# A change to a kernel

A Trainium2 kernel in raw Bass. Each change is traced through the code before it is run; then its result is given, and at the end why.

## The inputs

From the reference program:

~~~python
D_MODEL = 1024
BATCH = 1
SEQ = 1024
DEPTH = 2
GRID_W = 64
CTX_LEN = 256
N_MIXERS = 4
EPS = 1e-6
ROPE_THETA = 10000.0
BLOCK = 128
N_FOURIER_GROUPS = 4
FOURIER_GROUP = D_MODEL // N_FOURIER_GROUPS
CONV_WIDTH = 3
MLA_HEADS = 16
MLA_Q_RANK = 256
MLA_KV_RANK = 128
MLA_NOPE = 128
MLA_ROPE = 64
MLA_V = 128
MLA_SCALE = (MLA_NOPE + MLA_ROPE) ** -0.5
GQA_Q_HEADS = 16
GQA_KV_HEADS = 4
GQA_GROUP = GQA_Q_HEADS // GQA_KV_HEADS
GQA_HEAD_DIM = 64
GQA_SCALE = GQA_HEAD_DIM ** -0.5
WINDOW = 128
N_EXPERTS = 16
N_EXPERT_GROUPS = 4
EXPERTS_PER_GROUP = N_EXPERTS // N_EXPERT_GROUPS
TOP_K = 2
EXPERT_FF = 256
N_FOURIER_LAYERS = (DEPTH + 3) // N_MIXERS
N_CONV_LAYERS = (DEPTH + 2) // N_MIXERS
N_MLA_LAYERS = (DEPTH + 1) // N_MIXERS
N_GQA_LAYERS = DEPTH // N_MIXERS
kernel_name = "hybrid_interleaved_diffusion_backbone"
~~~

The reference program's inputs, by name, type and shape:

~~~text
x: float32 [1, 1024, 1024]
c: float32 [1, 1024]
ctx: float32 [1, 256, 1024]
c_ctx: float32 [1024]
w_ada: float32 [2, 1024, 6144]
b_ada: float32 [2, 6144]
norm_mix: float32 [2, 1024]
norm_ffn: float32 [2, 1024]
fourier_w_out: float32 [1, 1024, 1024]
conv_w_in: float32 [1, 1024, 3072]
conv_w: float32 [1, 3, 1024]
conv_w_out: float32 [1, 1024, 1024]
mla_w_in: float32 [0, 1024, 448]
mla_q_norm: float32 [0, 256]
mla_kv_norm: float32 [0, 128]
mla_w_uq: float32 [0, 256, 3072]
mla_w_ukv: float32 [0, 128, 4096]
mla_q_gain: float32 [0, 192]
mla_k_gain: float32 [0, 192]
mla_w_out: float32 [0, 2048, 1024]
gqa_w_in: float32 [0, 1024, 1536]
gqa_q_gain: float32 [0, 64]
gqa_k_gain: float32 [0, 64]
gqa_sink: float32 [0, 16]
gqa_w_out: float32 [0, 1024, 1024]
router_w: float32 [1024, 16]
router_bias: float32 [16]
moe_w_gate: float32 [2, 16, 1024, 256]
moe_w_up: float32 [2, 16, 1024, 256]
moe_w_down: float32 [2, 16, 256, 1024]
~~~

## The kernel

This version passes the check below. Parts that the changes do not touch are left out, as marked.

~~~python
import numpy as np
from contextlib import ExitStack
import concourse.bass as bass
from concourse import mybir
P = 128
SEQ, D = 1024, 1024
NT = SEQ // P
NC = D // P
BANK = 512
GROUPS, GROUP = 4, 256
EXPERTS, EGROUPS, PER_GROUP, TOP = 16, 4, 4, 2
FF = 256
PAIRS = SEQ * TOP
MAX_SLOTS = (PAIRS + EXPERTS * (P - 1)) // P
# ... lines 15 to 18 left out
TILES = [(1, 2), (257, 2), (513, 2), (769, 2), (2, 4), (514, 4), (4, 8), (0, 8)]
# ... lines 20 to 22 left out
def dft_tables():
    n = np.arange(512)[:, None]
    def pos(rows, k):
        a = 2 * np.pi * ((n[:rows] * k[None, :]) % SEQ) / SEQ
        t = np.concatenate([np.cos(a), np.sin(a)], 1) / np.sqrt(SEQ * GROUP)
        return t.reshape(rows // P, P, -1).transpose(1, 0, 2).reshape(P, -1)
    j = np.arange(256)
    parts = [pos(512, 2 * j + 1), pos(256, 4 * j[:128] + 2), pos(128, 8 * j[:128] + 4), pos(128, 8 * j[:128])]
    d = np.arange(P)[:, None]
    for parity in range(2):
        a = 2 * np.pi * ((d * (2 * j[None, :128] + parity)) % GROUP) / GROUP
# ... lines 34 to 41 stand in the diff
    t[:, C_IDENT:C_IDENT + P] = np.eye(P)
    t[:, C_ONES:C_ONES + P] = 1
    t[:, C_LOWER:C_LOWER + P] = i[:, None] < i[None, :]
    t[:, C_ROW:C_ROW + P] = i
    t[:, C_PRIO:C_PRIO + PER_GROUP] = PER_GROUP - np.arange(PER_GROUP)
# ... lines 47 to 53 stand in the diff
             router_w, router_bias, moe_w_gate, moe_w_up, moe_w_down, tables, constants, out):
    f32, f32r, i32, u32 = mybir.dt.float32, mybir.dt.float32r, mybir.dt.int32, mybir.dt.uint32
    ALU, ACT, X_AXIS = mybir.AluOpType, mybir.ActivationFunctionType, mybir.AxisListType.X
    top = ExitStack()
    ds = bass.ds
    def sem(name):
        return top.enter_context(nc.semaphore(name))
# ... lines 61 to 65 left out
    class Region:
        def __init__(self, start):
            self.at = start
        def put(self, name, shape, dt=f32):
            t = nc.alloc_sbuf_tensor_at(name, shape, dt, offset=self.at)
            self.at += (width(shape) + 31) // 32 * 32
            return t
    x_rows, out_rows = x[0], out[0]
# ... lines 74 to 76 left out
    X = keep.put("X", [P, NT, D])
# ... lines 78 to 80 left out
    K = keep.put("K", [P, N_CONST])
    ident, ones, lower = (K[:, a:a + P] for a in (C_IDENT, C_ONES, C_LOWER))
    RW = keep.put("RW", [P, NC, EXPERTS])
# ... lines 84 to 86 left out
    SC = keep.put("SC", [P, NC])
    NM = keep.put("NM", [P, 2, NC])
    AC = keep.put("AC", [P, 3, NC])
    SHS = keep.put("SHS", [P, 2, GROUPS])
    SS, VAR, SD, RS, RT = (keep.put(n, [P, NT]) for n in ("SS", "VAR", "SD", "RS", "RT"))
    TOKI = keep.put("TOKI", [P, MAX_SLOTS], u32)
    WOF = keep.put("WOF", [P, MAX_SLOTS])
    SEID = keep.put("SEID", [P, MAX_SLOTS + 1], i32)
    POSI = keep.put("POSI", [P, TOP, NT], u32)
    SQ = keep.put("SQ", [P, D])
    ada_at = keep.at
    ACC = keep.put("ACC", [P, ADA])
    WA = [keep.put(f"WA{i}", [P, NC, ADA_BLOCK]) for i in range(2)]
    fourier_at = keep.at
    phase = keep.at
# ... lines 102 to 114 left out
    EF = [r.put(f"EF{i}", [P, 2, 2, N_FREQ]) for i in range(2)]
# ... lines 116 to 120 left out
    FT = Region(fourier_at).put("FT", [P, NC, SEQ])
    WF = Region(fold_at).put("WF", [P, NC, D])
    VS = Region(ada_at - width(SQ.shape)).put("VS", [P, 2, N_FOLD])
    ST = Region(ada_at - width(SQ.shape)).put("ST", [EXPERTS, SEQ])
    r = Region(phase)
    WGU = [r.put(f"WGU{i}", [P, NC, 2 * FF]) for i in range(2)]
    WD = [r.put(f"WD{i}", [P, FF // P, D]) for i in range(2)]
    XG = [r.put(f"XG{i}", [P, D]) for i in range(2)]
    XT = [r.put(f"XT{i}", [P, NC, P]) for i in range(2)]
    YO = [r.put(f"YO{i}", [P, D]) for i in range(2)]
    HE = [r.put(f"HE{i}", [P, FF]) for i in range(2)]
    HET = [r.put(f"HET{i}", [P, FF // P, P]) for i in range(2)]
    SG = r.put("SG", [P, FF])
    NF0 = Region(tables_at).put("NF0", [P, D])
    r = Region(ada_at)
    H = [r.put(f"H{i}", [P, D]) for i in range(4)]
    HTM = [r.put(f"HTM{i}", [P, NC, P]) for i in range(2)]
    r = Region(phase)
    SMALL = r.put("SMALL", [P, 24, NT, EXPERTS])
    TINY = r.put("TINY", [P, 24, 40])
# ... lines 141 to 147 stand in the diff
    zt_at = r.at
    ZT = r.put("ZT", [P, NC, SEQ])
    u_at = r.at
    U = r.put("U", [P, SEQ + 2])
    assert r.at <= base + width(arena.shape) - 32, (r.at - base, width(arena.shape))
    NF = Region(u_at).put("NF", [P, D])
    rows_at = base + width(X.shape) + 2 * width(XS[0].shape)
    r = Region(rows_at)
    WINL = [r.put(f"WINL{i}", [P, NC, P], f32r) for i in range(2)]
    WINH = [r.put(f"WINH{i}", [P, NC, P], f32r) for i in range(2)]
    r = Region(rows_at)
    WINR = [r.put(f"WINR{i}", [P, NC, P]) for i in range(2)]
# ... lines 160 to 162 left out
    HTF = [r.put(f"HTF{i}", [P, SEQ]) for i in range(2)]
# ... lines 164 to 167 left out
    r = Region(phase)
    WOL, WOH = r.put("WOL", [P, NC, D], f32r), r.put("WOH", [P, NC, D], f32r)
    r = Region(ada_at + width(ACC.shape))
    ZH = [r.put(f"ZH{i}", [P, NC, P], f32r) for i in range(2)]
    ZL = [r.put(f"ZL{i}", [P, NC, P], f32r) for i in range(2)]
    PS = top.enter_context(nc.psum_tensor("PS", [P, 8, BANK], f32))
# ... lines 174 to 180 stand in the diff
    wf_in = [sem(f"wf_in{i}") for i in range(GROUPS)]
    wout_in = [sem(f"wout_in{i}") for i in range(4)]
    x_in = [sem(f"x_in{i}") for i in range(4)]
    res_in = [sem(f"res_in{i}") for i in range(NT)]
    wa_in = [sem(f"wa_in{i}") for i in range(4)]
    win_in = [sem(f"win_in{i}") for i in range(2)]
    h_stored = [sem(f"h_stored{i}") for i in range(4)]
# ... lines 188 to 204 stand in the diff
    PAIR_LOOPS = (MAX_SLOTS - 3) // 2
    PARTS = (1, 2, 0)
    NORMS = ((0, 1, 2, 3), (4, 5), (6,), (7,))
    ADA_MIXER = 2 * D // ADA_BLOCK
    ADA_EARLY = ADA_MIXER // 4
    ADA_LOADS = ADA_EARLY + (N_ADA - ADA_MIXER) // 2
    WA_ALL = [WA[0][:], WA[1][:], WAE[:, 0], WAE[:, 1]]
    ALWAYS = PAIRS // P // 2
    SLOTS_OF = [(MAX_SLOTS + 1) // 2, MAX_SLOTS // 2]
    def ada_columns(layer, b):
        return w_ada[layer].rearrange("(p k) n -> p k n", k=NC)[:, :, ds(b * ADA_BLOCK, ADA_BLOCK)]
# ... lines 216 to 227 stand in the diff
    def _(sp):
        sp.dma_start(K[:], constants).then_inc(consts_in, 16)
# ... lines 230 to 234 left out
        for b in range(ADA_MIXER):
            if b >= 4:
                sp.wait_ge(wa_used, b - 3)
            load_ada(sp, 0, b, b % 4)
        for par in range(2):
            sp.wait_ge(wa_used, ADA_MIXER - 3 + par)
            load_ada(sp, 0, ADA_MIXER + par, par)
        with sp.Fori(ADA_MIXER // 2 + 1, N_ADA // 2) as i:
# ... lines 243 to 250 stand in the diff
            for j, w in enumerate((moe_w_gate, moe_w_up)):
                src = w[layer].rearrange("e d f -> (e d) f")[ds(e * D, D), :].rearrange("(c p) f -> p c f", p=P)
                sp.dma_start(WGU[par][:, :, j * FF:(j + 1) * FF], src).then_inc(wgu_in[par], 16)
# ... lines 254 to 261 stand in the diff
            e1 = expert_of(s + 1) if load1 else None
            if load2:
                sp.wait_ge(gu_mm, s + (b + 1))
                load_gate_up(layer, e2, par)
            if load1:
# ... lines 267 to 282 stand in the diff
            slot(layer, 0, 0, first=True)
            def pair(i):
                for k in range(2):
                    slot(layer, 2 * i + (1 + k), 1 - k)
            def skip_pair(i):
                for par in range(2):
                    n = layer * SLOTS_OF[par]
                    sp.wait_ge(wgu_in[par], i * 32 + (2 - par + n) * 32)
# ... lines 291 to 298 stand in the diff
                with sp.Else():
                    skip_pair(i)
            if layer == 0:
                with sp.Fori(0, ADA_MIXER // 2) as i:
                    for k in range(2):
                        slot(layer, 2 * i + (1 + k), 1 - k)
                        sp.wait_ge(wa_used, 2 * i + (N_ADA + k - 1))
                        load_ada(sp, 1, 2 * i + k, k)
            with sp.Fori(0 if layer else ADA_MIXER // 2, ALWAYS) as i:
                pair(i)
            with sp.Fori(ALWAYS, PAIR_LOOPS) as i:
# ... lines 310 to 323 stand in the diff
                    sp.dma_start(WINR[par][:], src).then_inc(win_in[par], 16)
                def load_ada_pair(j):
                    for k in range(2):
# ... lines 327 to 336 stand in the diff
                    sp.wait_ge(cin_mm, n + 2)
                    load_win(1, PARTS[n], (n + 1) % 2)
                with sp.Fori(1, NC // 2) as i:
                    for k in range(2):
                        for n in range(3):
                            sp.wait_ge(cin_mm, 6 * i + (3 * k + n - 1))
                            sp.sem_inc(win_free, 1)
# ... lines 344 to 347 left out
                sp.wait_ge(cin_mm, 3 * NC)
                for q in range(4):
# ... lines 350 to 359 stand in the diff
            pool.memset(ACC[:], 0.0).then_inc(acc_clear, 1)
# ... lines 361 to 374 stand in the diff
            used = slots_used(pool)
            gather(layer, 0, 0)
# ... lines 377 to 400 stand in the diff
        def link(ins):
            count[0] += 1
            ins.then_inc(act_step, 1)
            act.wait_ge(act_step, count[0])
# ... lines 405 to 419 left out
        def root(tiles=range(NT)):
# ... lines 421 to 438 left out
        def pt_scale(g):
            act.wait_ge(pt_dve, 2 * g + 1)
            nc.scalar.activation(PT[:, 2 * g], PT[:, 2 * g], ACT.Copy,
                                 scale=AC[:, 1, 2 * g:2 * g + 1]).then_inc(pt_scaled, 1)
# ... lines 443 to 464 left out
        for ch in range(4, NC):
            mix_evac(ch)
        act.wait_ge(ef_ready, GROUPS)
        for m, (first, step) in enumerate(TILES):
# ... lines 469 to 477 left out
        for layer in range(2):
# ... lines 479 to 522 left out
            def slot(s, par, more=True):
                b = layer * MAX_SLOTS
                act.wait_ge(gu_mm, s + (b + 1))
                act.wait_ge(he_ready, s + b)
                nc.scalar.activation(SG[:], bank(2)[:, 0:FF], ACT.Silu).then_inc(silu_g, 1)
                if more:
                    xt_evac(s + 1, 1 - par)
# ... lines 530 to 540 left out
            used = slots_used(act)
            done = layer * MAX_SLOTS + 2
            with act.Fori(ALWAYS, PAIR_LOOPS) as i:
# ... lines 544 to 546 left out
                with act.Else():
                    act.wait_ge(xt_act, 2 * i + done)
                    for sig in (silu_g, xt_act):
                        act.sem_inc(sig, 2)
            with act.If(used > 2 * PAIR_LOOPS):
                slot(MAX_SLOTS - 2, 1)
                slot(MAX_SLOTS - 1, 0, more=False)
            with act.Else():
                act.wait_ge(xt_act, 2 * PAIR_LOOPS + done)
                act.sem_inc(silu_g, 2)
                act.sem_inc(xt_act, 1)
# ... lines 558 to 575 stand in the diff
                    act.wait_ge(win_in[par], loads * 16)
                    nc.scalar.activation(WINH[par][:], WINR[par][:], ACT.Copy).then_inc(win_high, 1)
                def c_gate(j):
                    act.wait_ge(cin_mm, 3 * j + 1)
                    act.wait_ge(u_ready, 2 * j)
                    for half in range(2):
                        nc.scalar.activation(CB[half][:], bank(3 * half), ACT.Copy).then_inc(cb_ready, 1)
                def b_gate(j, read):
                    act.wait_ge(cin_mm, 3 * j + 3)
                    if read is not None:
                        act.wait_ge(z_ready, read)
                    for half in range(2):
                        nc.scalar.activation(BB[:, half * BANK:(half + 1) * BANK], bank(3 * half + 2),
                                             ACT.Copy).then_inc(bb_ready, 1)
                high(0, 0, 1, None)
                high(1, 1, 1, None)
                act.wait_ge(cin_mm, 1)
                for half in range(2):
                    nc.scalar.activation(CB[half][:], bank(3 * half), ACT.Copy).then_inc(cb_ready, 1)
                high(2, 0, 2, 1)
                high(3, 1, 2, 2)
                b_gate(0, None)
                high(4, 0, 3, 3)
                c_gate(1)
                high(5, 1, 3, 4)
# ... lines 601 to 623 left out
    def _(dve):
        V = nc.vector
        count = [0]
        def link(ins):
            count[0] += 1
            ins.then_inc(dve_step, 1)
            dve.wait_ge(dve_step, count[0])
        norms = {"squares": 0, "roots": 0}
        def rstd(tiles=range(NT)):
# ... lines 633 to 656 left out
        def ada_block(dst, par, loads, step_at):
            dve.wait_ge(wa_in[par], loads * 16)
            for k in range(NC):
                ins = V.scalar_tensor_tensor(out=dst, in0=WA_ALL[par][:, k, :], scalar=SC[:, k:k + 1], in1=dst,
# ... lines 661 to 683 left out
        link(V.scalar_tensor_tensor(out=AC[:, 1, :], in0=bank(6)[:, NC:2 * NC], scalar=1.0, in1=NM[:, 0, :],
                                    op0=ALU.add, op1=ALU.mult))
# ... lines 686 to 717 left out
        for ch in range(4, NC):
# ... lines 719 to 735 left out
        for layer in range(2):
# ... lines 737 to 790 left out
            def tiny(i, n):
                return TINY[:, i, 0:n]
# ... lines 793 to 798 left out
            first, second, m1, m2 = t3(5), t3(6), t3(7), t3(8)
# ... lines 800 to 876 left out
            A = TOP * NT
            V.tensor_tensor(ROWHOT[:], row_f[:, :, None].to_broadcast([P, A, P]),
                            K[:, None, C_ROW:C_ROW + P].to_broadcast([P, A, P]), ALU.is_equal).then_inc(hot_ready, 1)
            link(V.tensor_tensor(SLOTHOT[:, :, 1, :], slot_f[:, :, None].to_broadcast([P, A, MAX_SLOTS]),
# ... lines 881 to 887 stand in the diff
                V.tensor_tensor(SLOTHOT[:, i * NT:(i + 1) * NT, 1, :], SLOTHOT[:, i * NT:(i + 1) * NT, 1, :],
# ... lines 889 to 895 stand in the diff
                dve.wait_ge(he_tr, s + (b + 1))
                V.tensor_copy(HET[par][:].rearrange("p f n -> p (f n)"), bank(3)[:, 0:FF]).then_inc(heT_ready, 1)
            def gated(s, par):
                dve.wait_ge(silu_g, s + (b + 1))
                V.tensor_tensor(HE[par][:], SG[:], bank(2)[:, FF:2 * FF], ALU.mult).then_inc(he_ready, 1)
# ... lines 901 to 910 stand in the diff
                s, par = 2 * i + (1 + k), 1 - k
# ... lines 912 to 918 stand in the diff
            for s in (1, 2):
# ... lines 920 to 926 stand in the diff
            def ada_of(i, k):
                if layer == 0:
                    ada_block(ACC[:, ds((2 * i + (k - 2)) * ADA_BLOCK, ADA_BLOCK)], k, i + ADA_LOADS,
                              (2 * i + (k - 2)) * (NC - 1) + count[0])
            def pair_if_used(i):
                with dve.If(used > 2 * i):
                    for k in range(2):
                        pair_slot(i, k)
                with dve.Else():
                    dve.wait_ge(yo_ready, 2 * i + b)
# ... lines 937 to 949 left out
            with dve.If(used > 2 * PAIR_LOOPS):
                for s in (MAX_SLOTS - 2, MAX_SLOTS - 1, MAX_SLOTS):
                    par = s % 2
                    heT_evac(s - 1, 1 - par)
                    if s < MAX_SLOTS:
# ... lines 955 to 961 stand in the diff
                dve.sem_inc(he_ready, 2)
                dve.sem_inc(xt_dve, 1)
                dve.sem_inc(yo_ready, 3)
            if layer == 0:
                dve.wait_ge(cols_mm, 2)
                link(V.tensor_copy(AC[:, 0, :], bank(6)[:, 0:NC]))
# ... lines 968 to 985 stand in the diff
                    dve.wait_ge(hT_high, ch + 1)
                    V.tensor_tensor(HTL[:, ch, :], HTF[ch % 2][:], HTH[:, ch, :].bitcast(f32),
                                    ALU.subtract).then_inc(hT_dve, 1)
                V.memset(U[:, 0:1], 0.0).then_inc(u_zero, 1)
                V.memset(U[:, SEQ + 1:SEQ + 2], 0.0).then_inc(u_zero, 1)
                dve.wait_ge(u_zero, 2)
                b1 = count[0]
                per_block = 3 + 2 * (NC - 1)
                def low(n, par):
                    dve.wait_ge(win_high, n + 1)
                    V.tensor_tensor(WINL[par][:], WINR[par][:], WINH[par][:].bitcast(f32),
                                    ALU.subtract).then_inc(win_low, 1)
                def taps(j):
                    dve.wait_ge(cin_mm, 3 * j + 2)
                    for half in range(2):
                        dve.wait_ge(cb_ready, 2 * j + (half + 1))
                        V.tensor_tensor(U[:, 1 + half * BANK:1 + (half + 1) * BANK], CB[half][:],
                                        bank(3 * half + 1), ALU.mult).then_inc(u_ready, 1)
                    dve.wait_ge(u_ready, 2 * j + 2)
                    at = j * per_block + b1
                    V.tensor_scalar(Z[:], U[:, 1:SEQ + 1], CW[:, 1, ds(j, 1)], None, ALU.mult).then_inc(dve_step, 1)
                    dve.wait_ge(dve_step, at + 1)
                    V.scalar_tensor_tensor(out=Z[:], in0=U[:, 0:SEQ], scalar=CW[:, 0, ds(j, 1)], in1=Z[:],
                                           op0=ALU.mult, op1=ALU.add).then_inc(dve_step, 1)
                    dve.wait_ge(dve_step, at + 2)
                    V.scalar_tensor_tensor(out=Z[:], in0=U[:, 2:SEQ + 2], scalar=CW[:, 2, ds(j, 1)], in1=Z[:],
                                           op0=ALU.mult, op1=ALU.add).then_inc(dve_step, 1)
                def gate(j):
# ... lines 1014 to 1016 left out
                    V.tensor_tensor(ZT[:, ds(j, 1), :].rearrange("p a n -> p (a n)"), Z[:], BB[:],
                                    ALU.mult).then_inc(z_ready, 1)
                    dve.wait_ge(z_ready, j + 1)
                    for k in range(2):
                        ada_block(ACC[:, ds((2 * j + (ADA_MIXER + k)) * ADA_BLOCK, ADA_BLOCK)], k,
                                  j + (ADA_LOADS + ADA_MIXER // 2 + 1), j * per_block + (3 + k * (NC - 1) + b1))
                for j in range(2):
                    low(3 * j, j)
                    if j:
                        gate(0)
                    low(3 * j + 1, 1 - j)
                    low(3 * j + 2, j)
                    taps(j)
                with dve.Fori(1, NC // 2) as i:
                    for k in range(2):
                        low(6 * i + 3 * k, k)
                        gate(2 * i + (k - 1))
                        low(6 * i + (3 * k + 1), 1 - k)
# ... lines 1035 to 1047 left out
    def _(pe):
        T = nc.tensor
        def columns():
            for j in range(2 * NC):
                ins = T.matmul(bank(6)[:, j:j + 1], ACC[:, j * P:(j + 1) * P], ones[:, 0:1], start=True, stop=True)
            ins.then_inc(cols_mm, 1)
        def row(piece, b):
            for h in range(2):
                ins = T.matmul(bank(b + h), ones, ACC[:, piece * D + h * BANK:piece * D + (h + 1) * BANK],
# ... lines 1057 to 1102 left out
        def fourier_out(m):
# ... lines 1104 to 1106 left out
            for ch in range(NC):
                if m == 0 and ch % 2 == 0:
                    pe.wait_ge(wf_in[ch // 2], 16)
                for h in range(2):
                    ins = T.matmul(bank(b + h), FT[:, ch, m * P:(m + 1) * P], WF[:, ch, h * BANK:(h + 1) * BANK],
# ... lines 1112 to 1137 left out
        for layer in range(2):
# ... lines 1139 to 1146 left out
            def hidden_transposed(m):
# ... lines 1148 to 1152 left out
                for ch in range(NC):
                    ins = T.transpose(bank(4, 2)[:, ch * P:(ch + 1) * P], H[m % 4][:, ch * P:(ch + 1) * P], ident)
# ... lines 1155 to 1167 left out
            for half in range(2):
                pe.wait_ge(scores_T, 2 * layer + half + 1)
                for m in range(4 * half, 4 * half + 4):
                    ins = T.transpose(bank(4)[:, m * EXPERTS:(m + 1) * EXPERTS], ST[:, m * P:(m + 1) * P],
# ... lines 1172 to 1178 left out
            for a in range(TOP * NT):
                ins = T.matmul(bank(5)[:, 0:2 * MAX_SLOTS], ROWHOT[:, a, :], SLOTHOT[:, a].rearrange("p k s -> p (k s)"),
                               start=a == 0, stop=a == TOP * NT - 1)
            ins.then_inc(table_mm, 1)
            def transposes(s, par, nth):
                pe.wait_ge(gathered[layer][par], nth * 16)
                for ch in range(NC):
                    ins = T.transpose(bank(0, 2)[:, ch * P:(ch + 1) * P], XG[par][:, ch * P:(ch + 1) * P], ident)
                ins.then_inc(xt_tr, 1)
            def gate_up(s, par, nth):
# ... lines 1189 to 1191 left out
                for ch in range(NC):
                    ins = T.matmul(bank(2), XT[par][:, ch, :], WGU[par][:, ch, :], start=ch == 0, stop=ch == NC - 1)
                ins.then_inc(gu_mm, 1)
            def hidden_transposes(s, par):
                for f in range(FF // P):
                    ins = T.transpose(bank(3)[:, f * P:(f + 1) * P], HE[par][:, f * P:(f + 1) * P], ident)
                ins.then_inc(he_tr, 1)
            def down(s, par, nth):
                pe.wait_ge(heT_ready, s + (b0 + 1))
                pe.wait_ge(wd_in[par], nth * 16 + layer * SLOTS_OF[par] * 16)
                for h in range(2):
                    for f in range(FF // P):
                        ins = T.matmul(bank(4 + h), HET[par][:, f, :], WD[par][:, f, h * BANK:(h + 1) * BANK],
                                       start=f == 0, stop=f == FF // P - 1)
                ins.then_inc(yd_mm, 1)
            def slot(s, par, nth, prev_nth, next_nth, more=True, last=False):
                pe.wait_ge(he_ready, s + b0)
                if not last:
                    gate_up(s, par, nth)
                hidden_transposes(s - 1, 1 - par)
                if more:
                    transposes(s + 1, 1 - par, next_nth)
                pe.wait_ge(yo_ready, s + (b0 - 1))
                down(s - 1, 1 - par, prev_nth)
# ... lines 1216 to 1228 left out
            used = slots_used(pe)
# ... lines 1230 to 1242 left out
            with pe.Else():
                pe.wait_ge(yd_mm, 2 * n + b0)
                pe.sem_inc(xt_tr, 1)
                pe.sem_inc(gu_mm, 2)
                pe.sem_inc(he_tr, 3)
                pe.sem_inc(yd_mm, 3)
# ... lines 1249 to 1270 stand in the diff
                            T.matmul(bank(b), WINH[par][:, ch, :], HTL[:, ch, cols], start=False, stop=False)
                        for half in range(2):
# ... lines 1273 to 1278 stand in the diff
                        cin(3 * j + idx, (j + idx) % 2, idx, 2 if j else None)
                with pe.Fori(1, NC // 2) as i:
# ... lines 1281 to 1283 left out
                pe.wait_ge(wa_used, 2 * N_ADA)
# ... lines 1285 to 1311 left out
~~~

## The check

Each version is built for the chip and then run in the instruction-level simulator with its race detector on. The run must end, and the outputs must be finite and agree with the reference within bounds. A version can fail by a data race, a semaphore race, a deadlock, NaN or inf, wrong values, a read of memory that it has not written, or a refusal by the build. The simulator fills memory that was never written with NaN and refuses most reads of bytes that still belong to an earlier tile.

## Change 1, to the kernel above

~~~diff
--- before.py
+++ after.py
@@ -34,8 +34,9 @@
         parts += [np.cos(a), np.sin(a), -np.sin(a)]
     return np.concatenate(parts, 1).astype(np.float32)
 C_IDENT, C_ONES, C_LOWER, C_ROW = 0, 128, 256, 384
-C_PRIO, C_TRI, C_STEP, C_TOKEN, C_SLOT = 512, 516, 772, 780, 788
-N_CONST = 788 + 40
+C_PRIO, C_TRI, C_STEP, C_TOKEN, C_SLOT = 512, 516, 772, 780, 796
+C_SPARE = C_SLOT + 40
+N_CONST = C_SPARE + 1
 def shape_constants():
     t = np.zeros((P, N_CONST), np.float32)
     i = np.arange(P)
@@ -47,7 +48,10 @@
     e = np.arange(EXPERTS)
     t[:, C_TRI:C_TRI + EXPERTS ** 2] = (e[None, :] < e[:, None]).reshape(-1)
     t[:, C_STEP:C_STEP + NT] = P * np.arange(NT)
-    t[:, C_TOKEN:C_TOKEN + NT] = i[:, None] + P * np.arange(NT)
+    for m, (first, step) in enumerate(TILES):
+        t[:, C_TOKEN + m] = first + step * i + 1
+        t[:, C_TOKEN + NT + m] = m * P + i + 1
+    t[:, C_SPARE] = SEQ + i + 1
     t[:, C_SLOT:C_SLOT + 40] = np.arange(40)
     return t
 def backbone(nc, x, c, w_ada, b_ada, norm_mix, norm_ffn, fourier_w_out, conv_w_in, conv_w, conv_w_out,
@@ -141,7 +145,6 @@
     ROWHOT = r.put("ROWHOT", [P, TOP * NT, P])
     SLOTHOT = r.put("SLOTHOT", [P, TOP * NT, 2, MAX_SLOTS])
     assert r.at <= base + width(arena.shape) - 32, (r.at - base, width(arena.shape))
-    CG = [Region(phase + 4096 * i).put(f"CG{i}", [P, D]) for i in range(8)]
     r = Region(phase)
     HTH = r.put("HTH", [P, NC, SEQ], f32r)
     HTL = r.put("HTL", [P, NC, SEQ], f32r)
@@ -174,7 +177,7 @@
     def bank(i, n=1):
         return PS[:, i:i + n, :].rearrange("p b n -> p (b n)")
     h_dram = [nc.dram_tensor(f"h_dram{i}", [SEQ, D], f32, kind="Internal").ap() for i in range(2)]
-    y_dram = [nc.dram_tensor(f"y_dram{i}", [MAX_SLOTS * P, D], f32, kind="Internal").ap() for i in range(2)]
+    x_dram = [nc.dram_tensor(f"x_dram{i}", [SEQ + P, D], f32, kind="Internal").ap() for i in range(2)]
     consts_in, small_in, c_in, tables_in = sem("consts_in"), sem("small_in"), sem("c_in"), sem("tables_in")
     bias_in, norm_row_in, out_done = (
         sem(n) for n in ("bias_in", "norm_row_in", "out_done"))
@@ -188,17 +191,18 @@
     gathered = [[sem(f"gathered{layer}_{i}") for i in range(2)] for layer in range(2)]
     wgu_in = [sem(f"wgu_in{i}") for i in range(2)]
     wd_in = [sem(f"wd_in{i}") for i in range(2)]
-    y_stored = [sem(f"y_stored{i}") for i in range(2)]
-    cg_in = [sem(f"cg_in{i}") for i in range(8)]
-    (y_filled, scores_T, pt_scaled, rs_ready, scaled, acc_clear, wa_used, silu_c, sq_done, var_ready, sd_ready, folds, cols_mm, cols_ready, step1_mm, pt_act,
+    x_stored = [sem(f"x_stored{i}") for i in range(2)]
+    y_scattered = [sem(f"y_scattered{i}") for i in range(2)]
+    x_back = [sem(f"x_back{i}") for i in range(NT)]
+    (y_added, moe_done, scores_T, pt_scaled, rs_ready, scaled, acc_clear, wa_used, silu_c, sq_done, var_ready, sd_ready, folds, cols_mm, cols_ready, step1_mm, pt_act,
      pt_dve, ef_ready, step2_mm, vs_ready, ft_act, ft_dve, rows_mm, row_evac, y_mm, x_ready, h_ready, h_tr,
      hT_ready, router_mm, scores_tr, mask_ready, rank_mm, hot_ready, table_mm, routed, xt_tr, xt_act, xt_dve,
-     gu_mm, silu_g, he_ready, he_tr, heT_ready, yd_mm, yo_ready, added, xn2_ready, conv_tr, hT_act,
+     gu_mm, silu_g, he_ready, he_tr, heT_ready, yd_mm, yo_ready, xn2_ready, conv_tr, hT_act,
      win_free, wout_high, wout_low, z_high, z_low, win_high, win_low, hT_high, hT_dve, cin_mm, cb_ready, bb_ready, u_ready, z_ready, u_zero) = (
-        sem(n) for n in ("y_filled scores_T pt_scaled rs_ready scaled acc_clear wa_used silu_c sq_done var_ready sd_ready folds cols_mm cols_ready step1_mm "
+        sem(n) for n in ("y_added moe_done scores_T pt_scaled rs_ready scaled acc_clear wa_used silu_c sq_done var_ready sd_ready folds cols_mm cols_ready step1_mm "
                          "pt_act pt_dve ef_ready step2_mm vs_ready ft_act ft_dve rows_mm row_evac y_mm x_ready "
                          "h_ready h_tr hT_ready router_mm scores_tr mask_ready rank_mm hot_ready table_mm routed "
-                         "xt_tr xt_act xt_dve gu_mm silu_g he_ready he_tr heT_ready yd_mm yo_ready added "
+                         "xt_tr xt_act xt_dve gu_mm silu_g he_ready he_tr heT_ready yd_mm yo_ready "
                          "xn2_ready conv_tr hT_act win_free wout_high wout_low z_high z_low win_high win_low hT_high hT_dve cin_mm cb_ready bb_ready u_ready z_ready u_zero").split())
     act_step, dve_step = sem("act_step"), sem("dve_step")
     block = top.enter_context(nc.Block())
@@ -216,12 +220,13 @@
     def load_ada(sp, layer, b, par):
         sp.dma_start(WA_ALL[par], ada_columns(layer, b)).then_inc(wa_in[par], 16)
     def tile_of(t, m):
-        first, step = TILES[m]
-        return t[:, :, first:first + (P - 1) * step + 1:step]
-    def fill_unused(sp, layer):
-        rows = y_dram[layer].rearrange("s (c n) -> s c n", n=P)
-        with sp.Fori(PAIRS // P, MAX_SLOTS) as s:
-            sp.dma_start(rows[ds(s * P, P), :, :], ones[:, None, :].to_broadcast([P, NC, P])).then_inc(y_filled, 16)
+        return t[:, :, m * P:(m + 1) * P]
+    def rows_of(t, layer, m):
+        first, step = (m * P, 1) if layer else TILES[m]
+        return t[ds(first, P, step=step), :]
+    def fill_spare_rows(pool, layer):
+        rows = x_dram[layer].rearrange("s (c n) -> s c n", n=P)
+        pool.dma_start(rows[SEQ:SEQ + P, :, :], ones[:, None, :].to_broadcast([P, NC, P])).then_inc(x_stored[layer], 16)
     def slots_used(engine):
         return engine.value_load(SEID[0:1, MAX_SLOTS:MAX_SLOTS + 1], min_val=PAIRS // P, max_val=MAX_SLOTS)
     @block.sync
@@ -243,8 +248,6 @@
             for par in range(2):
                 sp.wait_ge(wa_used, 2 * i + par - 1)
                 load_ada(sp, 0, 2 * i + par, par)
-        sp.wait_ge(consts_in, 16)
-        fill_unused(sp, 0)
         def expert_of(s):
             return sp.value_load(SEID[0:1, ds(s, 1)], min_val=0, max_val=EXPERTS - 1)
         def load_gate_up(layer, e, par):
@@ -254,8 +257,6 @@
         def load_down(layer, e, par):
             src = moe_w_down[layer].rearrange("e f d -> (e f) d")[ds(e * FF, FF), :].rearrange("(f p) d -> p f d", p=P)
             sp.dma_start(WD[par][:], src).then_inc(wd_in[par], 16)
-        def store_y(layer, s, par):
-            sp.dma_start(y_dram[layer][ds(s * P, P), :], YO[par][:]).then_inc(y_stored[par], 16)
         def slot(layer, s, par, first=False, load2=True, load1=True):
             b = layer * MAX_SLOTS
             e2 = expert_of(s + 2) if load2 else None
@@ -267,16 +268,12 @@
                 if not first:
                     sp.wait_ge(yd_mm, s + b)
                 load_down(layer, e1, 1 - par)
-            if not first:
-                sp.wait_ge(yo_ready, s + b)
-                store_y(layer, s - 1, 1 - par)
         for layer in range(2):
             for m in range(NT):
                 sp.wait_ge(h_ready, layer * NT + m + 1)
-                sp.dma_start(h_dram[layer][m * P:(m + 1) * P, :], H[m % 4][:]).then_inc(h_stored[m % 4], 16)
+                sp.dma_start(rows_of(h_dram[layer], layer, m), H[m % 4][:]).then_inc(h_stored[m % 4], 16)
             sp.wait_ge(routed, layer + 1)
             used = slots_used(sp)
-            sp.wait_ge(y_filled, 16 * (MAX_SLOTS - PAIRS // P) * (layer + 1))
             load_gate_up(layer, expert_of(0), 0)
             load_gate_up(layer, expert_of(1), 1)
             load_down(layer, expert_of(0), 0)
@@ -291,8 +288,6 @@
                     sp.sem_inc(wgu_in[par], 32)
                     sp.wait_ge(wd_in[par], i * 16 + (1 + n) * 16)
                     sp.sem_inc(wd_in[par], 16)
-                    sp.wait_ge(y_stored[par], i * 16 + n * 16)
-                    sp.sem_inc(y_stored[par], 16)
             def pair_if_used(i):
                 with sp.If(used > 2 * i):
                     pair(i)
@@ -310,14 +305,9 @@
                 pair_if_used(i)
             with sp.If(used > 2 * PAIR_LOOPS):
                 slot(layer, MAX_SLOTS - 2, 1, load2=False)
-                slot(layer, MAX_SLOTS - 1, 0, load2=False, load1=False)
-                slot(layer, MAX_SLOTS, 1, load2=False, load1=False)
             with sp.Else():
                 sp.wait_ge(wd_in[0], (PAIR_LOOPS + 1 + layer * SLOTS_OF[0]) * 16)
                 sp.sem_inc(wd_in[0], 16)
-                for par in range(2):
-                    sp.wait_ge(y_stored[par], (PAIR_LOOPS + layer * SLOTS_OF[par]) * 16)
-                    sp.sem_inc(y_stored[par], 16 * (SLOTS_OF[par] - PAIR_LOOPS))
             if layer == 0:
                 def load_win(j, part, par):
                     src = conv_w_in[0].rearrange("(c p) (s n) -> p c s n", p=P, s=3)[:, :, part, ds(j * P, P)]
@@ -327,10 +317,11 @@
                         sp.wait_ge(wa_used, 2 * j + (N_ADA + ADA_MIXER + k - 1))
                         load_ada(sp, 1, 2 * j + (ADA_MIXER + k), k)
                 load_ada_pair(0)
-                sp.wait_ge(added, 2 * NT - 4)
+                sp.wait_ge(moe_done, 1)
+                for m in range(NT):
+                    sp.dma_start(X[:, m, :], x_dram[0][m * P:(m + 1) * P, :]).then_inc(x_back[m], 16)
                 load_win(0, PARTS[0], 0)
                 load_win(0, PARTS[1], 1)
-                fill_unused(sp, 1)
                 sp.wait_ge(cin_mm, 1)
                 load_win(0, PARTS[2], 0)
                 for n in range(3):
@@ -350,10 +341,10 @@
                     sp.dma_start(WOR[:, 2 * q:2 * q + 2, :],
                                  conv_w_out[0, 2 * q * P:2 * (q + 1) * P, :].rearrange("(j p) n -> p j n", p=P)
                                  ).then_inc(wout_in[q], 16)
-        for m, (first, step) in enumerate(TILES):
-            sp.wait_ge(added, 2 * NT + 2 * (m + 1))
-            sp.dma_start(out_rows[ds(first, P, step=step), :], X[:, m, :]).then_inc(out_done, 16)
-        sp.wait_ge(out_done, 16 * NT)
+        sp.wait_ge(moe_done, 2)
+        sp.dma_start(out_rows.rearrange("(p r) d -> p (r d)", p=P),
+                     x_dram[1][0:SEQ, :].rearrange("(p r) d -> p (r d)", p=P)).then_inc(out_done, 16)
+        sp.wait_ge(out_done, 16)
     @block.gpsimd
     def _(pool):
         def bias_row(layer):
@@ -361,14 +352,31 @@
             pool.wait_ge(acc_clear, layer + 1)
             pool.dma_start(ACC[0:1, :], b_ada[layer:layer + 1, :]).then_inc(bias_in, 16)
         bias_row(0)
+        pool.wait_ge(consts_in, 16)
+        for layer in range(2):
+            fill_spare_rows(pool, layer)
         def gather(layer, s, par):
             pool.indirect_dma_start(out=XG[par][:], out_offset=None, in_=h_dram[layer],
-                                    in_offset=bass.IndirectOffsetOnAxis(ap=TOKI[:, s:s + 1], axis=0)
+                                    in_offset=bass.IndirectOffsetOnAxis(ap=TOKI[:, s:s + 1], axis=0),
+                                    bounds_check=SEQ - 1, oob_is_err=False
                                     ).then_inc(gathered[layer][par], 16)
-        def slot(layer, s, par):
-            pool.wait_ge(xt_tr, s + (layer * MAX_SLOTS + 1))
-            gather(layer, s + 2, par)
+        def scatter(layer, s):
+            pool.wait_ge(yo_ready, s + (layer * MAX_SLOTS + 1))
+            if s:
+                pool.wait_ge(y_scattered[layer], 16 * s)
+                pool.sem_inc(y_added, 1)
+            pool.indirect_dma_start(out=x_dram[layer], out_offset=bass.IndirectOffsetOnAxis(ap=TOKI[:, s:s + 1], axis=0),
+                                    in_=YO[s % 2][:], in_offset=None, compute_op=ALU.add
+                                    ).then_inc(y_scattered[layer], 16)
+        def slot(layer, s):
+            if s < MAX_SLOTS - 2:
+                pool.wait_ge(xt_tr, s + (layer * MAX_SLOTS + 1))
+                gather(layer, s + 2, s % 2)
+            scatter(layer, s)
         for layer in range(2):
+            for m in range(NT):
+                pool.wait_ge(x_ready, layer * NT + m + 1)
+                pool.dma_start(rows_of(x_dram[layer], layer, m), X[:, m, :]).then_inc(x_stored[layer], 16)
             for i in range(4):
                 pool.wait_ge(h_stored[i], 32 * (layer + 1))
             pool.wait_ge(routed, layer + 1)
@@ -377,24 +385,27 @@
             gather(layer, 1, 1)
             if layer == 0:
                 bias_row(1)
-            for i in range(PAIR_LOOPS + 1):
-                slots = range(2 * i, min(2 * i + 2, MAX_SLOTS - 2))
+            pool.wait_ge(x_stored[layer], 16 * (NT + 1))
+            for i in range(PAIR_LOOPS):
                 if i < ALWAYS:
-                    for s in slots:
-                        slot(layer, s, s % 2)
+                    slot(layer, 2 * i)
+                    slot(layer, 2 * i + 1)
                     continue
                 with pool.If(used > 2 * i):
-                    for s in slots:
-                        slot(layer, s, s % 2)
-            for par in range(2):
-                pool.wait_ge(y_stored[par], 16 * SLOTS_OF[par] * (layer + 1))
-            for q in range(TOP * NT):
-                n = layer * TOP * NT + q
-                if q >= 8:
-                    pool.wait_ge(added, n - 7)
-                pool.indirect_dma_start(out=CG[q % 8][:], out_offset=None, in_=y_dram[layer],
-                                        in_offset=bass.IndirectOffsetOnAxis(ap=POSI[:, q % 2, q // 2:q // 2 + 1], axis=0)
-                                        ).then_inc(cg_in[q % 8], 16)
+                    slot(layer, 2 * i)
+                    slot(layer, 2 * i + 1)
+                with pool.Else():
+                    pool.wait_ge(y_added, 2 * i + (layer * MAX_SLOTS - 1))
+                    pool.sem_inc(y_added, 2)
+            with pool.If(used > 2 * PAIR_LOOPS):
+                for s in range(2 * PAIR_LOOPS, MAX_SLOTS):
+                    slot(layer, s)
+                pool.wait_ge(y_scattered[layer], 16 * MAX_SLOTS)
+            with pool.Else():
+                pool.wait_ge(y_scattered[layer], (used + (used & 1)) * 16)
+                pool.sem_inc(y_added, MAX_SLOTS - 2 * PAIR_LOOPS)
+            pool.sem_inc(y_added, 1)
+            pool.sem_inc(moe_done, 1)
     @block.scalar
     def _(act):
         count = [0]
@@ -558,18 +569,15 @@
             if layer == 0:
                 for tiles in NORMS:
                     for m in tiles:
-                        act.wait_ge(added, 2 * (m + 1))
+                        act.wait_ge(x_back[m], 16)
                         squares(X[:, m, :], m)
                     root(tiles)
                 for ch in range(NC):
                     act.wait_ge(conv_tr, ch + 1)
                     if ch >= 2:
                         act.wait_ge(hT_dve, ch - 1)
-                    src = bank(2 * (ch % 2), 2)
-                    for a, n, tok, step in ((0, 4 * P, 1, 2), (4 * P, 2 * P, 2, 4), (6 * P, P, 4, 8), (7 * P, P, 0, 8)):
-                        ins = nc.scalar.activation(HTF[ch % 2][:, tok:SEQ:step], src[:, a:a + n], ACT.Identity,
-                                                   scale=AC[:, 1, ch:ch + 1], bias=AC[:, 0, ch:ch + 1])
-                    ins.then_inc(hT_act, 1)
+                    nc.scalar.activation(HTF[ch % 2][:], bank(6 - 2 * (ch % 2), 2), ACT.Identity,
+                                         scale=AC[:, 1, ch:ch + 1], bias=AC[:, 0, ch:ch + 1]).then_inc(hT_act, 1)
                 def high(n, par, loads, used):
                     if used is not None:
                         act.wait_ge(cin_mm, used)
@@ -881,7 +889,7 @@
                                  K[:, None, C_SLOT:C_SLOT + MAX_SLOTS].to_broadcast([P, A, MAX_SLOTS]), ALU.is_equal))
             for i in range(TOP):
                 V.tensor_tensor(SLOTHOT[:, i * NT:(i + 1) * NT, 0, :], SLOTHOT[:, i * NT:(i + 1) * NT, 1, :],
-                                K[:, C_TOKEN:C_TOKEN + NT][:, :, None].to_broadcast([P, NT, MAX_SLOTS]),
+                                K[:, C_TOKEN + n0:C_TOKEN + n0 + NT][:, :, None].to_broadcast([P, NT, MAX_SLOTS]),
                                 ALU.mult).then_inc(hot_ready, 1)
             dve.wait_ge(hot_ready, 5 * layer + 3)
             for i in range(TOP):
@@ -889,7 +897,10 @@
                                 tiny(8 + i, NT)[:, :, None].to_broadcast([P, NT, MAX_SLOTS]),
                                 ALU.mult).then_inc(hot_ready, 1)
             dve.wait_ge(table_mm, layer + 1)
-            link(V.tensor_copy(TOKI[:], bank(5)[:, 0:MAX_SLOTS]))
+            spare = tiny(22, MAX_SLOTS)
+            link(V.tensor_scalar(spare, bank(5)[:, 0:MAX_SLOTS], 0.0, K[:, C_SPARE:C_SPARE + 1], ALU.is_equal, ALU.mult))
+            link(V.scalar_tensor_tensor(out=TOKI[:], in0=bank(5)[:, 0:MAX_SLOTS], scalar=-1.0, in1=spare,
+                                        op0=ALU.add, op1=ALU.add))
             V.tensor_copy(WOF[:], bank(5)[:, MAX_SLOTS:2 * MAX_SLOTS]).then_inc(routed, 1)
             b = layer * MAX_SLOTS
             def heT_evac(s, par):
@@ -901,10 +912,10 @@
             def xt_evac(s, par):
                 dve.wait_ge(xt_tr, s + (b + 1))
                 V.tensor_copy(XT[par][:, 4:8, :].rearrange("p c n -> p (c n)"), bank(1)).then_inc(xt_dve, 1)
-            def y_evac(s, par, stored, never_stored=False):
+            def y_evac(s, par, free=True):
                 dve.wait_ge(yd_mm, s + (b + 1))
-                if not never_stored:
-                    dve.wait_ge(y_stored[par], stored * 16 + layer * SLOTS_OF[par] * 16)
+                if free:
+                    dve.wait_ge(y_added, s + (b - 1))
                 V.scalar_tensor_tensor(out=YO[par][:], in0=bank(4, 2), scalar=WOF[:, ds(s, 1)], in1=G2,
                                        op0=ALU.mult, op1=ALU.mult).then_inc(yo_ready, 1)
             def pair_slot(i, k):
@@ -912,7 +923,7 @@
                 heT_evac(s - 1, 1 - par)
                 gated(s, par)
                 xt_evac(s + 1, 1 - par)
-                y_evac(s - 1, 1 - par, i)
+                y_evac(s - 1, 1 - par)
             xt_evac(0, 0)
             gated(0, 0)
             xt_evac(1, 1)
@@ -920,7 +931,7 @@
                 heT_evac(s - 1, 1 - s % 2)
                 gated(s, s % 2)
                 xt_evac(s + 1, 1 - s % 2)
-                y_evac(s - 1, 1 - s % 2, 0, never_stored=layer == 0)
+                y_evac(s - 1, 1 - s % 2, free=False)
             used = slots_used(dve)
             if layer == 0:
                 dve.wait_ge(bias_in, 32)
@@ -955,7 +966,7 @@
                         gated(s, par)
                     if s + 1 < MAX_SLOTS:
                         xt_evac(s + 1, 1 - par)
-                    y_evac(s - 1, 1 - par, (s - 1) // 2)
+                    y_evac(s - 1, 1 - par)
             with dve.Else():
                 dve.wait_ge(yo_ready, 2 * PAIR_LOOPS + b)
                 dve.sem_inc(heT_ready, 3)
@@ -968,18 +979,12 @@
                 V.scalar_tensor_tensor(out=AC[:, 1, :], in0=bank(6)[:, NC:2 * NC], scalar=1.0, in1=NM[:, 1, :],
                                        op0=ALU.add, op1=ALU.mult).then_inc(cols_ready, 1)
                 dve.wait_ge(cols_ready, 2)
-            for tiles in NORMS:
-                for q in range(2 * tiles[0], 2 * tiles[-1] + 2):
-                    n = layer * TOP * NT + q
-                    dve.wait_ge(cg_in[q % 8], 16 * (2 * layer + q // 8 + 1))
-                    if q % 2:
-                        dve.wait_ge(added, n)
-                    V.tensor_tensor(X[:, q // 2, :], X[:, q // 2, :], CG[q % 8][:], ALU.add).then_inc(added, 1)
-                if layer == 0:
+            if layer == 0:
+                for tiles in NORMS:
                     rstd(tiles)
                     for m in tiles:
+                        dve.wait_ge(x_back[m], 16)
                         V.tensor_scalar(XN2[:, m, :], X[:, m, :], RS[:, m:m + 1], None, ALU.mult).then_inc(xn2_ready, 1)
-            if layer == 0:
                 for ch in range(NC):
                     dve.wait_ge(hT_act, ch + 1)
                     V.tensor_copy(HTH[:, ch, :], HTF[ch % 2][:]).then_inc(hT_high, 1)
@@ -1249,22 +1254,24 @@
             if layer == 0:
                 pe.wait_ge(wa_used, N_ADA + ADA_MIXER)
                 columns()
+                pe.wait_ge(cols_ready, 2)
                 pe.wait_ge(xn2_ready, NT)
-                for ch in range(NC):
+                def conv_transposes(ch):
                     if ch >= 2:
                         pe.wait_ge(hT_act, ch - 1)
-                        pe.wait_ge(hT_dve, ch - 1)
                     for m in range(NT):
-                        ins = T.transpose(bank(2 * (ch % 2), 2)[:, m * P:(m + 1) * P],
+                        ins = T.transpose(bank(6 - 2 * (ch % 2), 2)[:, m * P:(m + 1) * P],
                                           XN2[:, m, ch * P:(ch + 1) * P], ident)
                     ins.then_inc(conv_tr, 1)
-                pe.wait_ge(hT_act, NC)
-                pe.wait_ge(hT_dve, NC)
+                conv_transposes(0)
+                conv_transposes(1)
                 def cin(n, par, idx, read):
                     pe.wait_ge(win_low, n + 1)
                     if read is not None:
                         pe.wait_ge((cb_ready, u_ready, bb_ready)[idx], read)
                     for ch in range(NC):
+                        if isinstance(n, int) and n == 0:
+                            pe.wait_ge(hT_dve, ch + 1)
                         for half in range(2):
                             b, cols = 3 * half + idx, slice(half * BANK, (half + 1) * BANK)
                             T.matmul(bank(b), WINH[par][:, ch, :], HTH[:, ch, cols], start=ch == 0, stop=False)
@@ -1273,6 +1280,8 @@
                             b, cols = 3 * half + idx, slice(half * BANK, (half + 1) * BANK)
                             ins = T.matmul(bank(b), WINL[par][:, ch, :], HTH[:, ch, cols], start=False,
                                            stop=ch == NC - 1)
+                        if isinstance(n, int) and n == 0 and ch + 2 < NC:
+                            conv_transposes(ch + 2)
                     ins.then_inc(cin_mm, 1)
                 for j in range(2):
                     for idx in range(3):
~~~

### Trace

1. The hunks in order.
 - Constants: C_SLOT moves 788 to 796, C_SPARE = 836, N_CONST = 837; C_TOKEN gets 16 columns (tile-order ids plus 1, natural ids plus 1).
 - CG buffers and y_dram go; x_dram [1152, 1024] arrives. Semaphores y_stored, cg_in, y_filled and added go; x_stored, y_scattered, x_back, y_added and moe_done arrive.
 - tile_of becomes natural; rows_of and fill_spare_rows are added.
 - Sync: store_y and fill_unused go, h_dram rows are stored naturally, X is reloaded from x_dram[0], one final DMA goes to out.
 - Pool: X stores, bounded gather, accumulating scatter into x_dram.
 - ACT: squares wait on x_back; HTF is evacuated in one activation from banks 6-7 or 4-5.
 - DVE: TOKI arithmetic, y_evac waits on y_added, the combine goes.
 - PE: conv_transposes is split, two calls before cin and six inside cin n = 0; hT_dve is waited on per chunk.

2. Sizes. MAX_SLOTS = (2048 + 2032)//128 = 31, PAIR_LOOPS = 14, ALWAYS = 8, SLOTS_OF = [16, 15]. C_TOKEN covers 780..795, C_SLOT 796..835, C_SPARE 836, with no overlap. K grows from 3312 bytes (rounded 3328) to 3348 (rounded 3360), so 32 bytes. The arena total cannot be formed from the printed lines.

3. Is TOKI right? A used slot row holds token + 1 in bank 5. `spare` is 0 there, so TOKI = token. An empty row holds 0, `is_equal` gives 1, times SEQ + i + 1, then minus 1: SEQ + i. Each instruction has one PSUM tensor input, as the Trainium skill's PSUM page requires of VectorE. `n0` is set in left-out lines; layer * NT would fit.

4. Can the scatter lose additions? The DMA page says duplicates in one accumulating DMA lose addends, and another accumulate in flight can too. Inside a slot all rows belong to one expert and two choices of one token differ in expert; empty rows have distinct ids 1024..1151. Between slots, `pool.wait_ge(y_scattered[layer], 16 * s)` stands before scatter s, so scatters are serial. Before scatter 0, `pool.wait_ge(x_stored[layer], 16 * (NT + 1))` demands 144 = 8 stores + 1 fill. Closed by those two waits. The accumulate is issued from GpSimd, which the page demands.

5. Is YO free before y_evac(s)? It waits y_added >= s + b - 1. In layer 0, s = 2: needs 1; the pool reaches scatter(1), waits y_scattered >= 16 (scatter 0 landed), increments to 1. s = 17 needs 16, given in scatter(16) after slot 15 landed. Last, s = 30 needs 29, given at scatter(29) after slot 28. Does scatter(s-1) itself need evac(s)? It needs yo_ready s + b, i.e. evac(s-1), so no cycle.

6. Skipped pairs: the Else arm at i waits y_added >= 2i - 1 + b. After pair i-1 the count is exactly 2i - 1. Totals per layer: 30 + 1 = 31 with the tail; 27 + 3 + 1 = 31 without. Both meet b = 31 for layer 1. The drain wait (used + (used & 1)) * 16 matches an even number of scatters. These agree.

7. Gather with `bounds_check=SEQ - 1, oob_is_err=False`: empty rows leave the old bytes in XG. If an early slot has an empty row, those bytes come from an earlier user of the arena. Could a NaN sit there? XG lies over regions whose earlier layout is in left-out lines, so this stays open as a possible problem, not a shown one.

8. Layer 0 to conv. `sp.wait_ge(moe_done, 1)` precedes the X loads; the pool increments it after the last scatter landed. DVE and ACT each wait x_back[m] >= 16 before reading X[:, m]. Order of tokens: X is natural, the transposes put m at m*P, HTF is natural, ZT is natural, tile_of is natural. Consistent.

9. PSUM around conv. columns() writes bank 6; DVE reads it and brings cols_ready to 2; PE waits `cols_ready, 2` before the transposes write 6-7. cin(0) uses banks 0 and 3, transposes use 6-7 and 4-5. No bank is shared between cin(0) and the transposes.

10. Now the PE order at the start of conv. PE runs conv_transposes(0), conv_transposes(1), bringing conv_tr to 2. Next is cin(0, 0, 0, None), whose first line is `pe.wait_ge(win_low, n + 1)`, so win_low >= 1. Only after that wait come the loop over ch and `conv_transposes(ch + 2)`. Who gives win_low = 1?

11. The increment is in DVE `low`, first called as low(0, 0) in `for j in range(2)`. In program order this follows `for ch in range(NC): dve.wait_ge(hT_act, ch + 1)`, the HTH copy and the HTL subtraction for all eight chunks, and the U memsets. DVE therefore needs hT_act = 8 first. low is even defined after that loop, so no earlier call of it exists in layer 0.

12. hT_act is raised by ACT in `for ch in range(NC): act.wait_ge(conv_tr, ch + 1)`. Chunks 0 and 1 pass with conv_tr = 2 and give hT_act = 2. At ch = 2 ACT waits conv_tr >= 3. conv_tr 3 comes from conv_transposes(2), inside cin(0) at ch = 0, behind the win_low wait.

13. A second edge: low(0) also waits `win_high, 1`. `high(0, 0, 1, None)` stands after ACT's eight-chunk loop, so ACT too cannot supply it while held at conv_tr >= 3. Could another engine raise win_low or conv_tr? Sync's printed window only loads WINR and raises win_in; the pool touches neither. Final state: PE at win_low >= 1 with 0, ACT at conv_tr >= 3 with 2, DVE at hT_act >= 3 with 2. A closed ring.

14. Did the earlier version avoid it? All eight transposes stood before cin, so ACT and DVE could finish their loops and reach high(0) and low(0). The interleaving moved six transposes behind the wait without moving high or low forward.

15. Ranking. The ring of steps 10 to 13 depends on no data or timing and is certain on every schedule. The old XG bytes of step 7 would be met earlier but are only possible; the arena growth and `n0` rest on unseen lines. The forecast is that the kernel stops at the start of the conv mixer with PE, ACT and DVE waiting on each other.

Verdict before the run: it deadlocks (chance of passing: 3 in 100).

### Result

The version deadlocked.

~~~text
DeadlockException: Deadlock detected!
simulate(): machine quiescent with 17 timeline(s) still parked — deadlock:
  core 0 I-1613: parked on SemWait { wait: SyncWait { sync_type: semaphore, id: 183, ant_name: Some("x_ready"), wait_mode: sem_ge_imm, wait_value: Some(9), wait_reg: None }, receive_overhead_ns: 8 }
  core 0 I-2312: parked on SemWait { wait: SyncWait { sync_type: semaphore, id: 205, ant_name: Some("conv_tr"), wait_mode: sem_ge_imm, wait_value: Some(3), wait_reg: None }, receive_overhead_ns: 4 }
  core 0 I-3797: parked on SemWait { wait: SyncWait { sync_type: semaphore, id: 206, ant_name: Some("hT_act"), wait_mode: sem_ge_imm, wait_value: Some(3), wait_reg: None }, receive_overhead_ns: 7 }
[cut]
~~~

## Trying a fix

Steps 10 to 13 found this ring: the message's `conv_tr` >= 3 is ACT's wait and `hT_act` >= 3 is DVE's, with PE's `win_low` wait cut. The first `high` and `low` must precede both chunk loops, which keeps the interleaving; `x_ready` >= 9 only follows.

~~~diff
--- before.py
+++ after.py
@@ -573,4 +573,10 @@
                         squares(X[:, m, :], m)
                     root(tiles)
+                def high(n, par, loads, used):
+                    if used is not None:
+                        act.wait_ge(cin_mm, used)
+                    act.wait_ge(win_in[par], loads * 16)
+                    nc.scalar.activation(WINH[par][:], WINR[par][:], ACT.Copy).then_inc(win_high, 1)
+                high(0, 0, 1, None)
                 for ch in range(NC):
                     act.wait_ge(conv_tr, ch + 1)
@@ -579,9 +585,4 @@
                     nc.scalar.activation(HTF[ch % 2][:], bank(6 - 2 * (ch % 2), 2), ACT.Identity,
                                          scale=AC[:, 1, ch:ch + 1], bias=AC[:, 0, ch:ch + 1]).then_inc(hT_act, 1)
-                def high(n, par, loads, used):
-                    if used is not None:
-                        act.wait_ge(cin_mm, used)
-                    act.wait_ge(win_in[par], loads * 16)
-                    nc.scalar.activation(WINH[par][:], WINR[par][:], ACT.Copy).then_inc(win_high, 1)
                 def c_gate(j):
                     act.wait_ge(cin_mm, 3 * j + 1)
@@ -596,5 +597,4 @@
                         nc.scalar.activation(BB[:, half * BANK:(half + 1) * BANK], bank(3 * half + 2),
                                              ACT.Copy).then_inc(bb_ready, 1)
-                high(0, 0, 1, None)
                 high(1, 1, 1, None)
                 act.wait_ge(cin_mm, 1)
@@ -986,4 +986,9 @@
                         dve.wait_ge(x_back[m], 16)
                         V.tensor_scalar(XN2[:, m, :], X[:, m, :], RS[:, m:m + 1], None, ALU.mult).then_inc(xn2_ready, 1)
+                def low(n, par):
+                    dve.wait_ge(win_high, n + 1)
+                    V.tensor_tensor(WINL[par][:], WINR[par][:], WINH[par][:].bitcast(f32),
+                                    ALU.subtract).then_inc(win_low, 1)
+                low(0, 0)
                 for ch in range(NC):
                     dve.wait_ge(hT_act, ch + 1)
@@ -997,8 +1002,4 @@
                 b1 = count[0]
                 per_block = 3 + 2 * (NC - 1)
-                def low(n, par):
-                    dve.wait_ge(win_high, n + 1)
-                    V.tensor_tensor(WINL[par][:], WINR[par][:], WINH[par][:].bitcast(f32),
-                                    ALU.subtract).then_inc(win_low, 1)
                 def taps(j):
                     dve.wait_ge(cin_mm, 3 * j + 2)
@@ -1027,6 +1028,6 @@
                                   j + (ADA_LOADS + ADA_MIXER // 2 + 1), j * per_block + (3 + k * (NC - 1) + b1))
                 for j in range(2):
-                    low(3 * j, j)
                     if j:
+                        low(3 * j, j)
                         gate(0)
                     low(3 * j + 1, 1 - j)
~~~

`low(0, 0)` now needs only `win_high` 1, and `high(0, 0, 1, None)` only the first `WINR` load, so PE enters `cin` and feeds chunks 2 to 7. The counts of `win_high` and `win_low` stay the same. The new risk is that `WINH[0]` is written while PE still reads `XN2`, whose place is on a left-out line; likely they are apart. Faults later in the kernel may still have been hidden, which keeps the odds moderate. Chance of passing: 77 in 100.

The patched version passed the check.

The run confirms that the first `high` and `low` break the ring; the patched version was not run on a chip. The patch cures the fault and keeps the interleaving, but chunk 0 now waits for the first `WINR` load. "must precede both chunk loops" is too strong: inside each loop, before its wait for chunk 2, would also serve. That `WINH[0]` and `XN2` lie apart was a guess at a left-out line. The try names only `WINH[0]`, but the moved `low(0, 0)` also writes `WINL[0]` before the transposes have finished reading `XN2`, so the same guess covers that buffer.

## Why change 1 failed

The deciding rule comes from the code: each engine executes its waits in program order, so a wait ahead of moved work must be satisfiable without that work. Before the change all eight chunks of transposes stood ahead of `cin`, so ACT and DVE could finish their loops and reach `high` and `low`. A chip would hang too (not run); the hang page of the Trainium skill names unsatisfiable semaphore waits as a cause.

The trace in hindsight. The forecast was right, and steps 10 to 13 decided it. The reached counts in step 13 are read from the code, since the message prints only the values waited for. Step 13 has one false statement: "Sync's printed window only loads WINR and raises win_in". The printed sync code also issues `load_ada`, the `conv_w_out` loads and `sp.sem_inc(win_free, 1)`; none raises `win_low` or `conv_tr`, so the ring stands. Step 7 left the stale XG bytes open, step 2 the arena total, and step 3 guessed `n0`. The patched version touches none of these. Its build shows that the printed arena asserts hold; for the stale bytes and `n0`, its passing run shows only that the simulator accepted them with these inputs. Step 4's claim that a token's two experts differ also rests on left-out lines.

To carry over. When producer work is interleaved into a consumer loop, check every wait ahead of the moved work: whichever engine raises that semaphore must be able to do so, in its own program order, before the moved work has run.
